# Final residual add and output transpose of the last layer moved onto the tensor engine, accumulating in all eight PSUM banks

A Trainium2 kernel in raw Bass, reviewed for correctness before it was run.

## The reference

~~~python
import jax, jax.numpy as jnp
from jax import lax
import numpy as np
D_MODEL = 1024
BATCH = 1
SEQ = 512
DEPTH = 2
HEAD_DIM = 64
FOX_HEADS = 16
SWA_Q_HEADS = 16
SWA_KV_HEADS = 2
SWA_GROUP = SWA_Q_HEADS // SWA_KV_HEADS
WINDOW = 128
BLOCK = 128
D_FF = 4 * D_MODEL
ROPE_THETA = 10000.0
NORM_EPS = 1e-6
N_MIXERS = 2
N_FOX = (DEPTH + 1) // 2
N_SWA = DEPTH // 2
FOX_IN = 3 * FOX_HEADS * HEAD_DIM + FOX_HEADS
SWA_IN = (SWA_Q_HEADS + 2 * SWA_KV_HEADS) * HEAD_DIM
kernel_name = "fox_swa_sink_hybrid_sandwich"
def rms_norm(x, g):
    xf = x.astype(jnp.float32)
    y = xf * lax.rsqrt(jnp.mean(xf * xf, axis=-1, keepdims=True) + NORM_EPS)
    return (y * g.astype(jnp.float32)).astype(x.dtype)
def rope(x, positions):
    half = HEAD_DIM // 2
    inv_freq = 1.0 / (ROPE_THETA ** (jnp.arange(0, HEAD_DIM, 2, dtype=jnp.float32) / HEAD_DIM))
    ang = positions.astype(jnp.float32)[..., None] * inv_freq
    cos = jnp.cos(ang)[:, :, None, :].astype(x.dtype)
    sin = jnp.sin(ang)[:, :, None, :].astype(x.dtype)
    x1, x2 = x[..., :half], x[..., half:]
    return jnp.concatenate([x1 * cos - x2 * sin, x2 * cos + x1 * sin], axis=-1)
def fox_attention(h, w_in, b_f, w_out):
    B, S, _ = h.shape
    nb = S // BLOCK
    hd_all = FOX_HEADS * HEAD_DIM
    proj = h @ w_in
    scale = HEAD_DIM ** -0.5
    q = proj[..., :hd_all].reshape(B, S, FOX_HEADS, HEAD_DIM) * scale
    k = proj[..., hd_all:2 * hd_all].reshape(B, S, FOX_HEADS, HEAD_DIM)
    v = proj[..., 2 * hd_all:3 * hd_all].reshape(B, S, FOX_HEADS, HEAD_DIM)
    log_f = jax.nn.log_sigmoid((proj[..., 3 * hd_all:] + b_f).astype(jnp.float32))
    c = jnp.cumsum(log_f, axis=1).transpose(0, 2, 1)
    qb = q.transpose(0, 2, 1, 3).reshape(B, FOX_HEADS, nb, BLOCK, HEAD_DIM).transpose(2, 0, 1, 3, 4)
    cq = c.reshape(B, FOX_HEADS, nb, BLOCK).transpose(2, 0, 1, 3)
    kt = k.transpose(0, 2, 1, 3)
    vt = v.transpose(0, 2, 1, 3)
    key_pos = jnp.arange(S)
    def query_block(args):
        q_blk, c_blk, i = args
        s = jnp.einsum('bhqd,bhkd->bhqk', q_blk, kt, preferred_element_type=jnp.float32)
        s = s + c_blk[..., None] - c[:, :, None, :]
        q_pos = i * BLOCK + jnp.arange(BLOCK)
        s = jnp.where(key_pos[None, :] <= q_pos[:, None], s, -jnp.inf)
        p = jax.nn.softmax(s, axis=-1).astype(vt.dtype)
        return jnp.einsum('bhqk,bhkd->bhqd', p, vt)
    o = lax.map(query_block, (qb, cq, jnp.arange(nb)))
    o = o.transpose(1, 0, 3, 2, 4).reshape(B, S, hd_all)
    return o @ w_out
def swa_sink_attention(h, positions, w_in, sinks, w_out):
    B, S, _ = h.shape
    nb = S // BLOCK
    qd = SWA_Q_HEADS * HEAD_DIM
    kvd = SWA_KV_HEADS * HEAD_DIM
    proj = h @ w_in
    scale = HEAD_DIM ** -0.5
    q = rope(proj[..., :qd].reshape(B, S, SWA_Q_HEADS, HEAD_DIM), positions) * scale
    k = rope(proj[..., qd:qd + kvd].reshape(B, S, SWA_KV_HEADS, HEAD_DIM), positions)
    v = proj[..., qd + kvd:].reshape(B, S, SWA_KV_HEADS, HEAD_DIM)
    q = q.reshape(B, nb, BLOCK, SWA_KV_HEADS, SWA_GROUP, HEAD_DIM)
    k = k.reshape(B, nb, BLOCK, SWA_KV_HEADS, HEAD_DIM)
    v = v.reshape(B, nb, BLOCK, SWA_KV_HEADS, HEAD_DIM)
    def band(t):
        prev = jnp.pad(t, ((0, 0), (1, 0), (0, 0), (0, 0), (0, 0)))[:, :-1]
        return jnp.concatenate([prev, t], axis=2)
    kb, vb = band(k), band(v)
    s = jnp.einsum('bnqhgd,bnshd->bhgnqs', q, kb, preferred_element_type=jnp.float32)
    qi = jnp.arange(BLOCK)[:, None]
    kj = jnp.arange(2 * BLOCK)[None, :]
    diff = qi + BLOCK - kj
    in_window = (diff >= 0) & (diff < WINDOW)
    key_exists = (jnp.arange(nb)[:, None, None] > 0) | (kj >= BLOCK)[None]
    mask = in_window[None] & key_exists
    s = jnp.where(mask, s, -jnp.inf)
    sink = sinks.astype(jnp.float32).reshape(SWA_KV_HEADS, SWA_GROUP)[None, :, :, None, None, None]
    m = jnp.maximum(jnp.max(s, axis=-1, keepdims=True), sink)
    e = jnp.exp(s - m)
    denom = jnp.sum(e, axis=-1, keepdims=True) + jnp.exp(sink - m)
    p = (e / denom).astype(vb.dtype)
    o = jnp.einsum('bhgnqs,bnshd->bnqhgd', p, vb).reshape(B, S, qd)
    return o @ w_out
def squared_relu_mlp(h, w_up, w_down):
    return jnp.square(jax.nn.relu(h @ w_up)) @ w_down
def setup_inputs(seed: int = 0) -> dict:
    key = jax.random.key(seed)
    ks = jax.random.split(key, 14)
    f32 = jnp.float32
    nrm = lambda k, shape, s: jax.random.normal(k, shape, f32) * s
    return {
        "x": nrm(ks[0], (BATCH, SEQ, D_MODEL), 1.0),
        "positions": jnp.broadcast_to(jnp.arange(SEQ, dtype=jnp.int32)[None, :], (BATCH, SEQ)),
        "fox_w_in": nrm(ks[1], (N_FOX, D_MODEL, FOX_IN), D_MODEL ** -0.5),
        "fox_b_f": 3.0 + nrm(ks[2], (N_FOX, FOX_HEADS), 1.0),
        "fox_w_out": nrm(ks[3], (N_FOX, FOX_HEADS * HEAD_DIM, D_MODEL), (FOX_HEADS * HEAD_DIM) ** -0.5),
        "swa_w_in": nrm(ks[4], (N_SWA, D_MODEL, SWA_IN), D_MODEL ** -0.5),
        "swa_sinks": nrm(ks[5], (N_SWA, SWA_Q_HEADS), 0.5),
        "swa_w_out": nrm(ks[6], (N_SWA, SWA_Q_HEADS * HEAD_DIM, D_MODEL), (SWA_Q_HEADS * HEAD_DIM) ** -0.5),
        "norm_pre_mix": 1.0 + nrm(ks[7], (DEPTH, D_MODEL), 0.02),
        "norm_post_mix": 1.0 + nrm(ks[8], (DEPTH, D_MODEL), 0.02),
        "norm_pre_ffn": 1.0 + nrm(ks[9], (DEPTH, D_MODEL), 0.02),
        "norm_post_ffn": 1.0 + nrm(ks[10], (DEPTH, D_MODEL), 0.02),
        "mlp_w_up": nrm(ks[11], (DEPTH, D_MODEL, D_FF), D_MODEL ** -0.5),
        "mlp_w_down": nrm(ks[12], (DEPTH, D_FF, D_MODEL), D_FF ** -0.5),
    }
def reference(x, positions, fox_w_in, fox_b_f, fox_w_out, swa_w_in, swa_sinks, swa_w_out,
              norm_pre_mix, norm_post_mix, norm_pre_ffn, norm_post_ffn, mlp_w_up, mlp_w_down):
    for i in range(DEPTH):
        j = i // N_MIXERS
        h = rms_norm(x, norm_pre_mix[i])
        if i % N_MIXERS == 0:
            h = fox_attention(h, fox_w_in[j], fox_b_f[j], fox_w_out[j])
        else:
            h = swa_sink_attention(h, positions, swa_w_in[j], swa_sinks[j], swa_w_out[j])
        x = x + rms_norm(h, norm_post_mix[i])
        h = rms_norm(x, norm_pre_ffn[i])
        h = squared_relu_mlp(h, mlp_w_up[i], mlp_w_down[i])
        x = x + rms_norm(h, norm_post_ffn[i])
    return x
_drawn_inputs = setup_inputs
def setup_inputs(seed=0):
    import zlib
    import numpy as np
    out = dict(_drawn_inputs(seed))
    spreads = {}
    factors = {'swa_sinks': 7.165, 'norm_post_mix': 3.006, 'norm_pre_ffn': 3.299, 'norm_post_ffn': 10.1}
    for name, (base, spread) in spreads.items():
        noise = np.random.default_rng([zlib.crc32(name.encode()), seed]).standard_normal(out[name].shape)
        drawn = base * np.exp(spread * noise) if base else spread * noise
        out[name] = __import__('jax').numpy.asarray(drawn.astype(out[name].dtype))
    for name, factor in factors.items():
        out[name] = (out[name] * factor).astype(out[name].dtype)
    return out
~~~

## The kernel before

This version passed the check below.

Parts that the change does not touch are left out, as marked.

~~~python
from contextlib import ExitStack
import numpy as np
import concourse.bass as bass
from concourse import mybir
F32 = mybir.dt.float32
F32R = mybir.dt.float32r
I32 = mybir.dt.int32
ALU = mybir.AluOpType
ACT = mybir.ActivationFunctionType
AX_X = mybir.AxisListType.X
P = 128
SEQ = 512
D = 1024
D_FF = 4096
HD = 64
HEADS = 16
KV_HEADS = 2
GROUP = HEADS // KV_HEADS
NB = SEQ // P
KT = D // P
PAIRS = HEADS // 2
QD = HEADS * HD
KVD = KV_HEADS * HD
FOX_IN = 3 * QD + HEADS
EPS = 1e-6
SCALE = HD ** -0.5
NEG = -1e30
ROPE_THETA = 10000.0
RING = 4
RAW = 2
MLP_AHEAD = 2
FIRST_SPLITS = (3, 6)
AHEAD = RING - 1
F_CHUNK = 16
CHUNKS = D_FF // P // F_CHUNK
HALVES = F_CHUNK // KT
W_FOX = 0
W_FOX_OUT = W_FOX + 1 + 3 * PAIRS
W_MLP = [W_FOX_OUT + KT, 0]
MLP_TILES = CHUNKS * (F_CHUNK + KT * HALVES)
W_SWA = W_MLP[0] + MLP_TILES
W_SWA_OUT = W_SWA + 2 + PAIRS
W_MLP[1] = W_SWA_OUT + KT
W_END = W_MLP[1] + MLP_TILES
G_FOX = 0
G_FOX_OUT = G_FOX + 1 + 3 * PAIRS
G_MLP = [G_FOX_OUT + KT, 0]
MLP_GROUPS = CHUNKS * (F_CHUNK + KT)
G_SWA = G_MLP[0] + MLP_GROUPS
G_SWA_OUT = G_SWA + 2 + PAIRS
G_MLP[1] = G_SWA_OUT + KT
EARLY = 6
TABLE_SLOT = HEADS - 1
FOX_OFF = [0, 128, 384, 768]
FOX_PT = [0, 512, 896, 1152]
FOX_P = 1280
SWA_P = NB * 2 * P
DIRECT = 2
DVE_SCALES = 1
# ... lines 60 to 68 left out
def trunk(nc, x, positions, fox_w_in, fox_b_f, fox_w_out, swa_w_in, swa_sinks, swa_w_out,
          norm_pre_mix, norm_post_mix, norm_pre_ffn, norm_post_ffn, mlp_w_up, mlp_w_down, out):
    with ExitStack() as ctx:
        def sb(name, shape, dt=F32):
            return ctx.enter_context(nc.sbuf_tensor(name, shape, dt))
        def sem(name):
            return ctx.enter_context(nc.semaphore(name))
# ... lines 76 to 87 left out
        tmp = sb("tmp", [P, 4, SEQ])
        rstd = sb("rstd", [P, SEQ])
        sq_sum = sb("sq_sum", [P, SEQ])
        cos_t = sb("cos_t", [P, SEQ])
        sin_t = sb("sin_t", [P, SEQ])
        ident = sb("ident", [P, P])
        ones = sb("ones", [P, P])
        ident_r = sb("ident_r", [P, P], F32R)
        masks = sb("masks", [P, 6 * P], F32R)
        gains = sb("gains", [P, 4, 2, KT])
        freq_row = sb("freq_row", [1, P])
        freq = sb("freq", [P, 1])
# ... lines 100 to 108 left out
        rden = sb("rden", [P, 2, NB])
        o_hi, o_lo = act[:, 0:8, :], act[:, 8:16, :]
        u_hi, u_lo = act[:, 0:F_CHUNK, :], act[:, F_CHUNK:2 * F_CHUNK, :]
        y_flat = yT[:, :, :].rearrange("p k t -> p (k t)")
        prob = [y_flat[:, h * FOX_P:(h + 1) * FOX_P] for h in range(2)]
        swa_prob = [y_flat[:, h * SWA_P:(h + 1) * SWA_P] for h in range(2)]
        rope = [y_flat[:, (5 + i) * SEQ:(6 + i) * SEQ] for i in range(3)]
        unrotated = [tmp[:, 1, :], tmp[:, 2, :]]
        swapped = [rope[0], tmp[:, 3, :]]
        x_in = y_flat.rearrange("p (b d) -> p b d", b=NB)
        mask_src = xT[:, KT - 2:KT, :].rearrange("p k t -> p (k t)")[:, 0:6 * P]
        def fox_ops(p, side):
            s = 16 + 8 * (p % 2) + 4 * side
            return act[:, s, :], act[:, s + 1, :], act[:, s + 2, :], act[:, s + 3, :]
        def swa_q(p, side):
            s = 16 + 3 * (p % 2)
            return act[:, s + side, :], act[:, s + 2, :]
        def swa_q_low(p):
            return act[:, 22 + p % 2, :]
        k_rotated = y_flat[:, 2 * SWA_P:2 * SWA_P + SEQ]
        def swa_k(kv, side):
            return act[:, 24 + kv, :], act[:, 26 + 2 * kv + side, :]
        def fox_scaled(p):
            return (tmp[:, 1, :], tmp[:, 2, :]) if p else (y_flat[:, 0:SEQ], y_flat[:, SEQ:2 * SEQ])
        def half(side):
            return slice(HD * side, HD * side + HD)
        def bank(name):
            return ctx.enter_context(nc.psum_tensor(name, [P, SEQ], F32))
        acc = [bank(f"acc{i}") for i in range(2)]
        logit = [bank(f"logit{i}") for i in range(2)]
        mlp_acc = acc + logit
        trans = [bank(f"trans{i}") for i in range(2)]
        mix = [bank(f"mix{i}") for i in range(2)]
        x_banks = [mix[0], acc[0], acc[1], mix[1], logit[0], logit[1], trans[0], trans[1]]
        c_dram = nc.dram_tensor("c_scratch", (HEADS, 2, SEQ), F32R).ap()
        raw_landed = [sem(f"raw_landed{i}") for i in range(RAW)]
        whi_done = sem("whi_done")
        wlo_done = sem("wlo_done")
        used = sem("used")
        acc_free = sem("acc_free")
        x_landed = [sem(f"x_landed{b}") for b in range(NB)]
        gain0_landed = sem("gain0_landed")
        small_landed = sem("small_landed")
        pos_landed = sem("pos_landed")
        pool_step = sem("pool_step")
        ident_done = sem("ident_done")
        const_done = sem("const_done")
        mask_done = sem("mask_done")
        freq_t = sem("freq_t")
        freq_done = sem("freq_done")
        angle_done = sem("angle_done")
        table_done = sem("table_done")
        xt_ready = sem("xt_ready")
        x_done = sem("x_done")
        sq_done = sem("sq_done")
        stat_done = sem("stat_done")
        xsq_done = sem("xsq_done")
        ssq_done = sem("ssq_done")
        eps_set = sem("eps_set")
        r0_step = sem("r0_step")
        rstd_done = sem("rstd_done")
        hh_done = sem("hh_done")
        h_done = sem("h_done")
        yn_done = sem("yn_done")
        dve_step = sem("dve_step")
        squared = sem("squared")
        uhi_done = sem("uhi_done")
# ... lines 176 to 226 left out
        FOX_S, FOX_T = HEADS * NB, PAIRS * 7
        SWA_T0 = FOX_T + 1
        @block.sync
        def _(sp):
# ... lines 231 to 270 left out
            for k in range(KT):
                sp.wait_ge(fin_done, k + 1)
                sp.dma_start(outr[k], yT[:, k, :].rearrange("p (b f) -> p b f", b=NB)).then_inc(stored, 16)
            sp.wait_ge(stored, 16 * KT)
        @block.gpsimd
# ... lines 276 to 370 left out
        def _(pe):
            def project(n, g, rhs_hi, rhs_lo, k0=0, k1=KT, first=True, last=True, rhs_ready=None, starts=True,
                        looped=False, rw=0, rg=0):
                if k0 == 0 and starts:
# ... lines 375 to 385 left out
                return mm
            def finish(mm):
                mm.then_inc(used, 1)
            def of(t):
                return lambda k: t[:, k, :]
# ... lines 391 to 394 left out
            def post_stat(norm):
                pe.wait_ge(ssq_done, (norm // 2 + 1) * (KT - 2))
                nc.tensor.matmul(mix[norm % 2][:, :], ones[:, :], rstd[:, :], start=True,
                                 stop=False).then_inc(stat_done, 1)
                pe.wait_ge(sq_done, (norm + 1) * KT)
                nc.tensor.matmul(mix[norm % 2][:, :], ones[:, :], tmp[:, (KT - 1) % 2, :], start=False,
                                 stop=True).then_inc(stat_done, 1)
            pe.wait_ge(ident_done, 1)
            for b in range(NB):
                pe.wait_ge(x_landed[b], 16)
                for k in range(KT):
                    mm = nc.tensor.transpose(x_banks[k][:, b * P:(b + 1) * P], x_in[:, b, k * P:(k + 1) * P],
                                             ident[:, :])
                    if b == NB - 1:
                        mm.then_inc(xt_ready, 1)
            def x_stat(norm):
                pe.wait_ge(xsq_done, norm // 2 * (KT - 2))
                nc.tensor.matmul(mix[norm % 2][:, :], ones[:, :], sq_sum[:, :], start=True,
                                 stop=False).then_inc(stat_done, 1)
                pe.wait_ge(sq_done, (norm + 1) * KT)
                nc.tensor.matmul(mix[norm % 2][:, :], ones[:, :], tmp[:, (KT - 1) % 2, :], start=False,
                                 stop=True).then_inc(stat_done, 1)
            def first_tiles(n, g, norm, count):
                for k in range(KT):
# ... lines 419 to 427 left out
                if norm > 0:
                    x_stat(norm)
            pe.wait_ge(x_done, 3)
            first_tiles(W_FOX, G_FOX, 0, 1)
            pe.wait_ge(const_done, 1)
            nc.tensor.transpose(mix[1][:, 0:1], freq_row[0:1, :], ident[0:1, 0:1]).then_inc(freq_t, 1)
            def fox_proj(pair, k0, k1):
                if pair == PAIRS:
# ... lines 436 to 443 left out
            def fox_logits(hd, qb):
# ... lines 445 to 461 left out
                nc.tensor.matmul(s[:, qs], ident_r[:, :], masks[:, P:2 * P], start=False,
                                 stop=True).then_inc(s_ready, 1)
            def fox_transposes(hd, i):
                j = fox_t(hd, i)
# ... lines 466 to 469 left out
                for kb in ((0,), (1,), (2, 3))[i]:
                    for qb in range(kb, NB):
                        c = FOX_OFF[qb] + kb * P
                        mm = nc.tensor.transpose(trans[j % 2][:, at:at + P], prob[hd % 2][:, c:c + P], ident[:, :])
                        at += P
                mm.then_inc(t_ready, 1)
            def value_transposes(j, ready, count):
                pe.wait_ge(ready, count)
                if j >= 2:
                    pe.wait_ge(t_free, j - 1)
                for b in range(NB):
                    mm = nc.tensor.transpose(trans[j % 2][:, b * P:(b + 1) * P], tmp[:, 0, b * P:(b + 1) * P],
                                             ident[:, :])
                mm.then_inc(t_ready, 1)
            def fox_mix(hd):
                p = hd // 2
# ... lines 486 to 489 left out
                for kb in range(NB):
                    n = (NB - kb) * P
                    pt = slice(FOX_PT[kb], FOX_PT[kb] + n)
                    for v, t in ((v_hi, pt_hi), (v_hi, pt_lo), (v_lo, pt_hi)):
                        mm = nc.tensor.matmul(o[:, kb * P:SEQ], v[:, p % 2, kb, :], t[:, pt],
                                              start=(kb == 0 and v is v_hi and t is pt_hi),
                                              stop=(kb == NB - 1 and v is v_lo))
                mm.then_inc(pv_done, 1)
            def steps(at, n):
                end = min(at + n, 3 * KT * PAIRS)
# ... lines 500 to 589 left out
            def swa_logits(hd, i):
# ... lines 591 to 605 left out
                for e in range(2):
# ... lines 607 to 611 left out
                    mm = nc.tensor.matmul(to, q2[:, qs], k2[:, ks], start=False, stop=e == 1)
                mm.then_inc(s_ready, 1)
            def swa_t(hd, i):
                return SWA_T0 + 2 * hd + i
            def swa_transposes(hd, i):
# ... lines 617 to 621 left out
                for e in range(2):
                    kb = 2 * i + e
                    for own, qb in ((1, kb), (0, kb + 1)):
                        if qb < NB:
                            c = qb * 2 * P + own * P
                            at = e * 2 * P + (1 - own) * P
                            mm = nc.tensor.transpose(trans[j % 2][:, at:at + P], swa_prob[hd % 2][:, c:c + P], ident[:, :])
                mm.then_inc(t_ready, 1)
            def swa_mix(hd):
                pe.wait_ge(t_free, swa_t(hd, 1) + 1)
                pe.wait_ge(o_done, HEADS + hd - 1)
                o = mix[hd % 2]
                for kb in range(NB):
                    n = P * min(2, NB - kb)
                    for v, t in ((v_hi, pt_hi), (v_hi, pt_lo), (v_lo, pt_hi)):
                        mm = nc.tensor.matmul(o[:, kb * P:kb * P + n], v[:, 0, kb, :], t[:, kb * 2 * P:kb * 2 * P + n],
                                              start=(kb == 0 and v is v_hi and t is pt_hi), skip_group_check=True,
                                              stop=(kb == NB - 1 and v is v_lo))
                mm.then_inc(pv_done, 1)
            swa_proj(0, 0, KT)
            value_transposes(FOX_T, v_scaled, 1)
            swa_proj(1, 0, KT)
            swa_proj(2, 0, 4)
            swa_logits(0, 0)
            swa_logits(0, 1)
            swa_proj(2, 4, KT)
            for h in range(HEADS):
                pair, k0 = h // 2 + 3, h % 2 * 4
                nxt = h + 1 < HEADS
                out_steps = h >= HEADS - 2
                k_out = 3 * (h - HEADS + 2)
                def swa_early(k):
                    if out_steps:
                        for o in range(2):
                            early_out(W_SWA_OUT, G_SWA_OUT, HEADS, k, o)
                swa_proj(pair, k0, k0 + 1)
                if nxt:
                    swa_logits(h + 1, 0)
                swa_proj(pair, k0 + 1, k0 + 2)
                if nxt:
                    swa_logits(h + 1, 1)
                if h >= 1:
                    swa_mix(h - 1)
                swa_early(k_out)
                swa_transposes(h, 0)
                swa_proj(pair, k0 + 2, k0 + 3)
                swa_early(k_out + 1)
                swa_transposes(h, 1)
                swa_proj(pair, k0 + 3, k0 + 4)
                swa_early(k_out + 2)
            swa_mix(HEADS - 1)
            out_proj(W_SWA_OUT, G_SWA_OUT, 5, HEADS)
            mlp(1, 6)
            for k in range(KT):
                pe.wait_ge(x_done, KT * 4 + k + 1)
                if k >= 2:
                    pe.wait_ge(fin_done, k - 1)
                for b in range(NB):
                    mm = nc.tensor.transpose(trans[k % 2][:, b * P:(b + 1) * P], xT[:, k, b * P:(b + 1) * P],
                                             ident[:, :])
                mm.then_inc(fin_ready, 1)
        @block.scalar
        def _(sc):
            def split(n, r=0):
                if n >= W_END:
                    return
                sc.wait_ge(raw_landed[n % RAW], 16 * (n // RAW + 1) + r * (16 // RAW))
                if n >= RING:
                    sc.wait_ge(used, n - RING + 1 + r)
                nc.scalar.activation(w_hi[:, n % RING, :, :], w_raw[:, n % RAW, :, :], ACT.Copy).then_inc(whi_done, 1)
            def squares(norm, k, src, ready, count):
                sc.wait_ge(ready, count)
                to = tmp[:, k % 2, :]
                if norm % 2:
                    if k == 0:
                        to = rstd[:, :]
                    elif k >= 3:
                        sc.wait_ge(ssq_done, norm // 2 * (KT - 2) + k - 2)
                elif norm == 0:
                    if k >= 2:
                        sc.wait_ge(stat_done, k - 1)
                elif k == 0:
                    to = sq_sum[:, :]
                elif k >= 3:
                    sc.wait_ge(xsq_done, (norm // 2 - 1) * (KT - 2) + k - 2)
                nc.scalar.activation(to, src, ACT.Square).then_inc(sq_done, 1)
            def root(norm):
                sc.wait_ge(stat_done, stats_before(norm + 1))
                if norm == 0:
                    sc.wait_ge(eps_set, 1)
                nc.scalar.activation(tmp[:, 3, :], mix[norm % 2][:, :], ACT.Ln, scale=1.0 / D,
                                     bias=eps[:, 0:1]).then_inc(r0_step, 1)
                sc.wait_ge(r0_step, 2 * norm + 1)
                nc.scalar.activation(tmp[:, 3, :], tmp[:, 3, :], ACT.Exp, scale=-0.5).then_inc(r0_step, 1)
            def pre_tiles(kind, layer, norm, n=0, ahead=0, splits=()):
                i = norm // 2
                for k in range(KT):
                    sc.wait_ge(x_done, i * KT + k + 1)
                    nc.scalar.activation(h_hi[:, k, :], xT[:, k, :], ACT.Copy,
                                         scale=gains[:, kind, layer, k:k + 1]).then_inc(hh_done, 1)
                    squares(norm, k, xT[:, k, :], x_done, i * KT + k + 1)
                    if k in splits:
                        split(1 + splits.index(k))
                for i in range(ahead):
                    split(n + i)
                root(norm)
            nc.scalar.preload_act_table_set("natural_log_exp_and_others")
            with nc.allow_non_contiguous_dma(reason="small vectors, feature-major"):
                for i, g in enumerate((norm_pre_mix, norm_post_mix, norm_pre_ffn, norm_post_ffn)):
                    for layer in range(2):
                        sc.dma_start(gains[:, i, layer, :], g[layer].rearrange("(k p) -> p k", p=P)).then_inc(
                            gain0_landed if i == layer == 0 else small_landed, 16)
                sc.wait_ge(ident_done, 1)
# ... lines 735 to 737 left out
            nc.scalar.activation(ident_r[:, :], ident[:, :], ACT.Copy)
            nc.scalar.activation(masks[:, :], mask_src, ACT.Copy).then_inc(mask_done, 1)
            split(0)
            sc.wait_ge(gain0_landed, 16)
# ... lines 742 to 769 left out
            def high_v(j, slot):
                sc.wait_ge(t_ready, j + 1)
                nc.scalar.activation(v_hi[:, slot, :, :].rearrange("p b n -> p (b n)"), trans[j % 2][:, :],
                                     ACT.Copy).then_inc(vh_done, 1)
            def high_t(j, at, n, free):
                sc.wait_ge(t_ready, j + 1)
                if free:
                    sc.wait_ge(pv_done, free)
                nc.scalar.activation(pt_hi[:, at:at + n], trans[j % 2][:, 0:n], ACT.Copy).then_inc(th_done, 1)
            def fox_high_t(hd, i):
                high_t(fox_t(hd, i), FOX_PT[i], (512, 384, 384)[i], hd)
            def high_o(hd, rows):
                p, side = divmod(hd % HEADS, 2)
                sc.wait_ge(pv_done, hd + 1)
                nc.scalar.activation(o_hi[half(side), p, :], mix[hd % 2][rows, :], ACT.Copy).then_inc(oh_done, 1)
            fox_high_q(0)
            split(W_FOX + RING)
# ... lines 787 to 869 left out
            def swap_first(g, i):
                sc.wait_ge(used, g + 1 + W_SWA - G_SWA)
                if i == 1:
                    sc.wait_ge(rstd_done, 5)
                elif i == 2:
                    sc.wait_ge(rope_done, 1)
# ... lines 876 to 879 left out
            def unrotated_copy(g, i):
                sc.wait_ge(used, g + 1 + W_SWA - G_SWA)
                if i >= DIRECT + 3:
                    sc.wait_ge(swap_landed[i % 2], 64 * ((i - 3) // 2))
                nc.scalar.activation(unrotated[i % 2], acc[g % 2][:, :], ACT.Copy).then_inc(rot_done, 1)
            def swa_high_k(kv):
                sc.wait_ge(rope_done, 1)
# ... lines 887 to 890 left out
            def swa_high_q(p):
                sc.wait_ge(rope_done, 2 + p)
                if p < DIRECT:
                    for side in range(2):
                        nc.scalar.activation(swa_q(p, side)[0][half(side), :], rope[2][half(side), :], ACT.Copy,
                                             scale=SCALE)
                nc.scalar.activation(swa_q(p, 0)[1], rope[2], ACT.Copy, scale=SCALE).then_inc(hi_done, 1)
            def swa_scale(hd):
                sc.wait_ge(rden_done, hd + 1)
# ... lines 900 to 903 left out
            def swa_exp(hd, i):
# ... lines 905 to 909 left out
                for e in range(2):
                    qb = 2 * i + e
                    last = nc.scalar.activation(swa_prob[hd % 2][:, qb * 2 * P:(qb + 1) * 2 * P],
                                                logit[j % 2][:, e * 2 * P:(e + 1) * 2 * P], ACT.Exp,
                                                bias=nmax[:, hd % 2, qb:qb + 1],
                                                accum_out=rsum[:, hd % 2, qb:qb + 1])
# ... lines 916 to 929 left out
            split(W_SWA + 1 + RING)
            swa_exp(0, 0)
            swa_high_q(1)
            swa_exp(0, 1)
            split(W_SWA + 2 + RING)
            split(W_SWA + 3 + RING)
            swa_scale(0)
            for h in range(HEADS):
                even, p = h % 2 == 0, h // 2
                nxt, rotates = h + 1 < HEADS, p + 2 < PAIRS
                if even and rotates:
                    unrotated_copy(G_SWA + 2 + p + 2, 3 + p)
                if nxt:
                    swa_exp(h + 1, 0)
                if not even and p + 3 < PAIRS:
                    split(W_SWA + 4 + p + RING)
                if h >= 1:
                    high_o(HEADS + h - 1, half((h - 1) // GROUP))
                if not even and rotates:
                    swa_high_q(p + 2)
                swa_high_t(h, 0)
                if nxt:
                    swa_exp(h + 1, 1)
                swa_high_t(h, 1)
                if nxt:
                    swa_scale(h + 1)
                if h == 0:
                    swa_high_k(1)
            high_o(2 * HEADS - 1, half(1))
            out_proj(1, W_SWA_OUT, G_SWA_OUT, 5)
            mlp(1, 6)
            for k in range(KT):
                sc.wait_ge(fin_ready, k + 1)
                nc.scalar.activation(yT[:, k, :], trans[k % 2][:, :], ACT.Copy).then_inc(fin_done, 1)
        @block.vector
        def _(ve):
            steps = [0]
            def own(ins):
                steps[0] += 1
                ins.then_inc(dve_step, 1)
                ve.wait_ge(dve_step, steps[0])
            f32 = lambda ap: ap.bitcast(F32)
            def split(n, r=0):
                if n >= W_END:
                    return
                ve.wait_ge(whi_done, n + 1 + r)
                nc.vector.tensor_tensor(w_lo[:, n % RING, :, :], w_raw[:, n % RAW, :, :],
                                        f32(w_hi[:, n % RING, :, :]), ALU.subtract).then_inc(wlo_done, 1)
            def root(norm, n=None):
                ve.wait_ge(r0_step, 2 * norm + 1)
                own(nc.vector.tensor_scalar(tmp[:, 2, :], mix[norm % 2][:, :], -0.5 / D, -0.5 * EPS, ALU.mult, ALU.add))
                if n is not None:
                    split(n)
                ve.wait_ge(r0_step, 2 * norm + 2)
                own(nc.vector.tensor_tensor(tmp[:, 2, :], tmp[:, 2, :], tmp[:, 3, :], ALU.mult))
                own(nc.vector.tensor_tensor(tmp[:, 2, :], tmp[:, 2, :], tmp[:, 3, :], ALU.mult))
                nc.vector.scalar_tensor_tensor(rstd[:, :], tmp[:, 2, :], 1.5, tmp[:, 3, :], ALU.add,
                                               ALU.mult).then_inc(rstd_done, 1)
                ve.wait_ge(rstd_done, norm + 1)
            def add_squares(norm, k):
                if 1 <= k <= KT - 2:
                    if k >= 2:
                        ve.wait_ge(ssq_done, norm // 2 * (KT - 2) + k - 1)
                    ve.wait_ge(sq_done, norm * KT + k + 1)
                    nc.vector.tensor_tensor(rstd[:, :], rstd[:, :], tmp[:, k % 2, :], ALU.add).then_inc(ssq_done, 1)
            def scaled_y(kind, layer, k, before):
                if k >= 2:
                    ve.wait_ge(x_done, before + k - 1)
                nc.vector.scalar_tensor_tensor(tmp[:, 2 + k % 2, :], yT[:, k, :], gains[:, kind, layer, k:k + 1],
                                               rstd[:, :], ALU.mult, ALU.mult).then_inc(yn_done, 1)
            def add_y(k, count):
                ve.wait_ge(yn_done, count)
                nc.vector.tensor_tensor(xT[:, k, :], xT[:, k, :], tmp[:, 2 + k % 2, :], ALU.add).then_inc(x_done, 1)
            def low_h(kind, layer, k, base):
                ve.wait_ge(hh_done, base + k + 1)
                nc.vector.scalar_tensor_tensor(h_lo[:, k, :], xT[:, k, :], gains[:, kind, layer, k:k + 1],
                                               f32(h_hi[:, k, :]), ALU.mult, ALU.subtract).then_inc(h_done, 1)
            def post_pre(kind, layer, norm, kind2, layer2):
                root(norm)
                base, before = (norm + 1) // 2 * KT, norm // 2 * KT
                def low(k):
                    if kind2 >= 0:
                        low_h(kind2, layer2, k, base)
                scaled_y(kind, layer, 0, base)
                for k in range(KT):
                    if k + 1 < KT:
                        scaled_y(kind, layer, k + 1, base)
                    add_y(k, before + k + 1)
                    if k >= 1:
                        low(k - 1)
                low(KT - 1)
            def gates():
                r = slice(P - 32, P)
                z, e, u, c = (tmp[r, i, :] for i in (1, 3, 0, 2))
                ve.wait_ge(used, W_FOX + 1)
                nc.vector.tensor_tensor(z, acc[G_FOX % 2][r, :], rstd[r, :], ALU.mult).then_inc(acc_free, 1)
                ve.wait_ge(acc_free, G_FOX + 1)
                own(nc.vector.tensor_scalar(z, z, b_f[r, 0:1], None, ALU.add))
                nc.vector.scalar_tensor_tensor(e, z, -1.0, z, ALU.mult, ALU.min).then_inc(gate_step, 1)
                fox_scale(0, 0)
                ve.wait_ge(gate_act, 1)
                own(nc.vector.tensor_scalar(u, e, 1.0, None, ALU.add))
                own(nc.vector.scalar_tensor_tensor(e, u, -1.0, e, ALU.add, ALU.subtract))
                nc.vector.memset(c, 0.0).then_inc(gate_step, 1)
                ve.wait_ge(gate_act, 2)
                own(nc.vector.tensor_tensor(u, u, e, ALU.subtract))
                own(nc.vector.scalar_tensor_tensor(z, z, 0.0, u, ALU.min, ALU.subtract))
                own(nc.vector.tensor_tensor_scan(e, z, c, 0.0, ALU.add, ALU.add))
                own(nc.vector.tensor_copy(pt_hi[r, 0:SEQ], e))
                nc.vector.tensor_tensor(pt_lo[r, 0:SEQ], e, f32(pt_hi[r, 0:SEQ]), ALU.subtract).then_inc(c_done, 1)
            def low_q(src, q1, high, end):
                for side in range(2):
                    last = nc.vector.scalar_tensor_tensor(q1[side][half(1 - side), :], src[half(side), :], SCALE,
                                                          f32(high[side][half(side), :]), ALU.mult, ALU.subtract)
                last.then_inc(end, 1)
            def fox_scale(p, i):
                ve.wait_ge(used, W_FOX + 2 + 3 * p + i)
                if p >= 2:
                    ve.wait_ge(qk_done, 2 * p - 1 + i)
                nc.vector.tensor_tensor(fox_scaled(p)[i], acc[(G_FOX + 1 + 3 * p + i) % 2][:, :], rstd[:, :],
                                        ALU.mult).then_inc(acc_free, 1)
            def fox_low_q(p):
                ve.wait_ge(hi_done, 2 * p + 1)
                q1 = [fox_ops(p, s)[0] for s in range(2)]
# ... lines 1054 to 1061 left out
            def fox_value(p):
                ve.wait_ge(used, W_FOX + 4 + 3 * p)
                nc.vector.tensor_tensor(tmp[:, 0, :], acc[(G_FOX + 3 + 3 * p) % 2][:, :], rstd[:, :],
                                        ALU.mult).then_inc(acc_free, 1)
            def value_copy(n, g):
                ve.wait_ge(used, n + 1)
                nc.vector.tensor_copy(tmp[:, 0, :], acc[g % 2][:, :]).then_inc(acc_free, 1)
            def low_v(j, slot, i):
                ve.wait_ge(vh_done, i + 1)
                nc.vector.tensor_tensor(v_lo[:, slot, :, :].rearrange("p b n -> p (b n)"), trans[j % 2][:, :],
                                        f32(v_hi[:, slot, :, :].rearrange("p b n -> p (b n)")),
                                        ALU.subtract).then_inc(t_free, 1)
            def low_t(i, j, at, n):
                ve.wait_ge(th_done, i + 1)
                nc.vector.tensor_tensor(pt_lo[:, at:at + n], trans[j % 2][:, 0:n], f32(pt_hi[:, at:at + n]),
                                        ALU.subtract).then_inc(t_free, 1)
            def fox_low_t(hd, i):
# ... lines 1079 to 1086 left out
            def fox_max(hd, qb):
                j = hd * NB + qb
                ve.wait_ge(s_ready, j + 1)
                nc.vector.reduce_max(nmax[:, hd % 2, qb:qb + 1], logit[j % 2][:, 0:(qb + 1) * P], AX_X,
                                     negate=True).then_inc(max_done, 1)
            def fox_norm(hd):
                ve.wait_ge(exp_done, (hd + 1) * NB)
# ... lines 1094 to 1113 left out
            def rotate_cos(g, i):
                ve.wait_ge(rot_done, i + 1)
                if i >= 1:
                    ve.wait_ge(rope_done, i)
                nc.vector.tensor_tensor(rope[1], acc[g % 2][:, :], cos_t[:, :], ALU.mult).then_inc(acc_free, 1)
            def rotate_sin(i):
                if i > DIRECT:
# ... lines 1121 to 1141 left out
            def out_proj(w0, g0, norm):
                for o in range(KT):
                    split(w0 + o + AHEAD)
                    ve.wait_ge(used, w0 + o + 1)
                    nc.vector.tensor_copy(yT[:, o, :], acc[(g0 + o) % 2][:, :]).then_inc(acc_free, 1)
                    add_squares(norm, o - 1)
            def mlp(layer, norm):
                n, g = W_MLP[layer], G_MLP[layer]
                for c in range(CHUNKS):
                    def hidden(j, r=0):
# ... lines 1152 to 1155 left out
                        nc.vector.scalar_tensor_tensor(tmp[:, j % 2, :], group_bank(g + j)[:, :], 0.0, rstd[:, :],
                                                       ALU.max, ALU.mult).then_inc(acc_free, 1)
                        ve.wait_ge(squared, i + 1 + r)
                        nc.vector.tensor_tensor(u_lo[:, j + r, :], tmp[:, 2 + j % 2, :], f32(u_hi[:, j + r, :]),
# ... lines 1160 to 1171 left out
                    if c < CHUNKS - 1:
                        with ve.Fori(0, KT // RING) as it:
                            r = it * RING
                            for o in range(RING):
                                for hf in range(HALVES):
                                    split(n + o * HALVES + hf + AHEAD, r * HALVES)
                                ve.wait_ge(used, n + (o + 1) * HALVES + r * HALVES)
                                nc.vector.tensor_copy(yT[:, o + r, :], group_bank(g + o)[:, :]).then_inc(acc_free, 1)
                    else:
                        for o in range(KT):
# ... lines 1182 to 1213 left out
            for k in range(KT):
                ve.wait_ge(xt_ready, k + 1)
                if k == 0:
                    ve.wait_ge(mask_done, 1)
                nc.vector.tensor_copy(xT[:, k, :], x_banks[k][:, :]).then_inc(x_done, 1)
                if k == 0:
                    split(0)
# ... lines 1221 to 1286 left out
            mlp(0, 3)
            post_pre(3, 0, 3, 0, 1)
            ve.wait_ge(stat_done, stats_before(5))
            value_copy(W_SWA, G_SWA)
            root(4)
            ve.wait_ge(table_done, 1)
            own(nc.vector.tensor_tensor(cos_t[:, :], cos_t[:, :], rstd[:, :], ALU.mult))
            rotate_cos(G_SWA + 1, 0)
            nc.vector.tensor_tensor(tmp[:, 0, :], tmp[:, 0, :], rstd[:, :], ALU.mult).then_inc(v_scaled, 1)
            split(W_SWA + AHEAD)
            own(nc.vector.tensor_tensor(sin_t[:, :], sin_t[:, :], rstd[:, :], ALU.mult))
            rotate_sin(0)
            rotate_cos(G_SWA + 2, 1)
# ... lines 1300 to 1310 left out
            split(W_SWA + 2 + RING)
            swa_norm(0)
            split(W_SWA + 3 + RING)
            for h in range(HEADS):
                even, p = h % 2 == 0, h // 2
                nxt, rotates = h + 1 < HEADS, p + 2 < PAIRS
                if nxt:
                    swa_max(h + 1, 0)
                if even and rotates:
                    rotate_cos(G_SWA + 2 + p + 2, 3 + p)
                if not even and rotates:
                    rotate_sin(3 + p)
                if nxt:
                    swa_max(h + 1, 1)
                if h >= 1:
                    low_o(HEADS + h - 1, half((h - 1) // GROUP))
                if not even and rotates:
                    swa_low_q(p + 2)
                swa_low_t(h, 0)
                swa_low_t(h, 1)
                if nxt:
                    swa_norm(h + 1)
                if h == 0:
                    swa_low_k(1, 2 * PAIRS + 4, k_done)
                if not even and p + 3 < PAIRS:
                    split(W_SWA + 4 + p + RING)
            low_o(2 * HEADS - 1, half(1))
            out_proj(W_SWA_OUT, G_SWA_OUT, 5)
            post_pre(1, 1, 5, 2, 1)
            for i in range(MLP_AHEAD):
                split(W_MLP[1] + AHEAD + i)
            root(6)
            mlp(1, 7)
            post_pre(3, 1, 7, -1, -1)
_INS = ["x", "positions", "fox_w_in", "fox_b_f", "fox_w_out", "swa_w_in", "swa_sinks", "swa_w_out",
        "norm_pre_mix", "norm_post_mix", "norm_pre_ffn", "norm_post_ffn", "mlp_w_up", "mlp_w_down"]
def kernel(**inputs):
    import numpy as _np
    import concourse.bacc as _bacc
    from concourse import mybir as _mybir
    from concourse.bass_utils import run_bass_kernel_spmd as _run
    nc = _bacc.Bacc("TRN2", target_bir_lowering=False, num_devices=1)
    arrays, args = {}, []
    for name in _INS:
        a = _np.ascontiguousarray(inputs[name])
        arrays[f"in_{name}_dram"] = a
        args.append(nc.dram_tensor(f"in_{name}_dram", a.shape, _mybir.dt.from_np(a.dtype), kind="ExternalInput").ap())
    args.append(nc.dram_tensor("out_0_dram", (1, SEQ, D), F32, kind="ExternalOutput").ap())
    trunk(nc, *args)
    r = _run(nc, [arrays], core_ids=[0])
    return r.results[0]["out_0_dram"]
~~~

## The change

The last residual `x + rms_norm(h)` used to be formed on the vector engine in `xT`, then transposed tile by tile through the two `trans` banks. The new version lets the tensor engine do the add. While the last norm's statistics are still being finished, it multiplies the `xT` tiles by the identity into eight separate banks. It then accumulates the scaled `yT` tiles onto them as `yn_done` rises. This removes eight vector adds and the two-bank ping-pong from the tail, and the scalar engine evacuates each bank straight into `yT` for the store.

~~~diff
--- before.py
+++ after.py
@@ -138,8 +138,9 @@
         logit = [bank(f"logit{i}") for i in range(2)]
         mlp_acc = acc + logit
         trans = [bank(f"trans{i}") for i in range(2)]
         mix = [bank(f"mix{i}") for i in range(2)]
+        out_banks = acc + logit + trans + mix
         x_banks = [mix[0], acc[0], acc[1], mix[1], logit[0], logit[1], trans[0], trans[1]]
         c_dram = nc.dram_tensor("c_scratch", (HEADS, 2, SEQ), F32R).ap()
         raw_landed = [sem(f"raw_landed{i}") for i in range(RAW)]
         whi_done = sem("whi_done")
@@ -672,14 +673,18 @@
             swa_mix(HEADS - 1)
             out_proj(W_SWA_OUT, G_SWA_OUT, 5, HEADS)
             mlp(1, 6)
             for k in range(KT):
-                pe.wait_ge(x_done, KT * 4 + k + 1)
-                if k >= 2:
-                    pe.wait_ge(fin_done, k - 1)
+                if k == KT - 1:
+                    pe.wait_ge(rstd_done, 8)
                 for b in range(NB):
-                    mm = nc.tensor.transpose(trans[k % 2][:, b * P:(b + 1) * P], xT[:, k, b * P:(b + 1) * P],
-                                             ident[:, :])
+                    nc.tensor.matmul(out_banks[k][:, b * P:(b + 1) * P], xT[:, k, b * P:(b + 1) * P], ident[:, :],
+                                     start=True, stop=False, skip_group_check=True)
+            for k in range(KT):
+                pe.wait_ge(yn_done, KT * 3 + k + 1)
+                for b in range(NB):
+                    mm = nc.tensor.matmul(out_banks[k][:, b * P:(b + 1) * P], yT[:, k, b * P:(b + 1) * P],
+                                          ident[:, :], start=False, stop=True, skip_group_check=True)
                 mm.then_inc(fin_ready, 1)
         @block.scalar
         def _(sc):
             def split(n, r=0):
@@ -959,9 +964,9 @@
             out_proj(1, W_SWA_OUT, G_SWA_OUT, 5)
             mlp(1, 6)
             for k in range(KT):
                 sc.wait_ge(fin_ready, k + 1)
-                nc.scalar.activation(yT[:, k, :], trans[k % 2][:, :], ACT.Copy).then_inc(fin_done, 1)
+                nc.scalar.activation(yT[:, k, :], out_banks[k][:, :], ACT.Copy).then_inc(fin_done, 1)
         @block.vector
         def _(ve):
             steps = [0]
             def own(ins):
@@ -1006,19 +1011,16 @@
                                                f32(h_hi[:, k, :]), ALU.mult, ALU.subtract).then_inc(h_done, 1)
             def post_pre(kind, layer, norm, kind2, layer2):
                 root(norm)
                 base, before = (norm + 1) // 2 * KT, norm // 2 * KT
-                def low(k):
-                    if kind2 >= 0:
-                        low_h(kind2, layer2, k, base)
                 scaled_y(kind, layer, 0, base)
                 for k in range(KT):
                     if k + 1 < KT:
                         scaled_y(kind, layer, k + 1, base)
                     add_y(k, before + k + 1)
                     if k >= 1:
-                        low(k - 1)
-                low(KT - 1)
+                        low_h(kind2, layer2, k - 1, base)
+                low_h(kind2, layer2, KT - 1, base)
             def gates():
                 r = slice(P - 32, P)
                 z, e, u, c = (tmp[r, i, :] for i in (1, 3, 0, 2))
                 ve.wait_ge(used, W_FOX + 1)
@@ -1340,9 +1342,12 @@
             for i in range(MLP_AHEAD):
                 split(W_MLP[1] + AHEAD + i)
             root(6)
             mlp(1, 7)
-            post_pre(3, 1, 7, -1, -1)
+            root(7)
+            for k in range(KT):
+                nc.vector.scalar_tensor_tensor(yT[:, k, :], yT[:, k, :], gains[:, 3, 1, k:k + 1], rstd[:, :],
+                                               ALU.mult, ALU.mult).then_inc(yn_done, 1)
 _INS = ["x", "positions", "fox_w_in", "fox_b_f", "fox_w_out", "swa_w_in", "swa_sinks", "swa_w_out",
         "norm_pre_mix", "norm_post_mix", "norm_pre_ffn", "norm_post_ffn", "mlp_w_up", "mlp_w_down"]
 def kernel(**inputs):
     import numpy as _np
~~~

## The check

The check is the build for the chip, then a run in the instruction-level simulator with its race detector on. The run must end, and the outputs must be finite and agree with the reference within bounds. The ways it can end:

A. it passes
B. a data race: two accesses to the same memory (SBUF, PSUM or DRAM) that nothing orders, a PSUM bank conflict among them
C. a semaphore race: a wait that different increments can meet, or an increment or clear that is not ordered with a wait and can change what the wait sees
D. deadlock or hang: instructions wait on each other for ever, whether the build finds the cycle, the simulator stops, or the run times out
E. NaN or inf turns up in an output or on the way
F. wrong values: finite, but they differ from the reference by more than the check allows
G. a read of memory that was never written or still holds another tile's data, or an access out of bounds
H. the build refuses the kernel: no space, an operand or instruction that the hardware rules do not allow, or a check of the builder such as low-precision accumulation
I. the chip stops the program with an error

## The review, before the run

**PSUM accumulation state (least trusted).** Each of the eight banks holds four column blocks, b = 0..3, of 128 fp32 columns each, which fills the 2 KiB bank. The first pass issues, for every b, a matmul into `out_banks[k][:, b * P:(b + 1) * P]` with `start=True, stop=False, skip_group_check=True`. The second pass comes back with `start=False` and expects to add.

The Trainium skill's PSUM page says a start matmul clears the written bits of the whole bank over the quadrants it writes, not just of its own columns. It leaves the data alone. Tracing one bank:
- b=0 start: bits set on columns 0–127.
- b=1 start: whole bank cleared, then 128–255 set.
- b=2 start: whole bank cleared, then 256–383 set.
- b=3 start: whole bank cleared, then 384–511 set.

When the `yT` pass arrives, b=0, 1 and 2 find clear bits and overwrite. Only b=3 adds. Tokens 0–383 therefore leave as `rms_norm(h)` alone, with the residual `x` lost; tokens 384–511 are right.

The unchanged code shows that the simulator follows this rule. `swa_mix` starts only at `kb == 0`, on columns 0–255, and first touches columns 256–511 with `start=False`. The mix banks are reused every second head, so that passes only if the single start clears the entire bank. `skip_group_check=True` silences the group check and does nothing for the bits.

The old tail used independent transposes with nothing to accumulate, so this could not arise there. One start per bank (`start=b == 0`) would be right, since the later blocks would find clear bits, overwrite and set them.

**Size of the error.** `norm_post_ffn` is scaled by 10.1, so after layer 0 `x` is of order 10, the same order as the final normed branch. Losing it in three quarters of the tokens is far outside any tolerance, and the values stay finite.

**Bank reuse.**
- acc and logit banks: `post_stat(7)` waits `sq_done` ≥ 64, and those squares follow the evacuations into `yT`. Safe, assuming the omitted `squares` calls read `yT` as their counterparts suggest.
- trans banks: the last `swa_mix` waits `t_free`, and `low_t` waits `th_done`, so both readers are done.
- `mix[0]`: its readers in `root(6)` precede the MLP's `acc_free` counts.
- `mix[1]`: it carries norm 7's statistic. `if k == KT - 1: pe.wait_ge(rstd_done, 8)` holds the write until both the scalar and vector reads are over.

**Semaphore counts.**
- `yn_done`: three `post_pre` calls give 24 and the new loop gives 8 more. The waits `KT * 3 + k + 1` run 25..32. Exact, with the vector engine as the only incrementer.
- `x_done` now ends at 32. The largest visible remaining wait is norm 6's, 24 + 8 = 32.
- `fin_ready` and `fin_done` each reach 8. Dropping the `fin_done` wait on the PE is sound because no bank is reused.

**Deadlock.** `root(7)` depends on `post_stat(7)`, which the PE issues before the new loop. The first pass needs only `rstd_done`, and the second needs `yn_done`. No cycle.

**`xT` reads.** The last writes are norm 5's `add_y`. The PE is ordered behind them through the MLP's input waits on `hh_done`/`h_done`.

**`yT` in place.** The scalar engine's square reads are ordered before the vector write through `sq_done`, `stat_done` and `r0_step`. The scalar copy back into `yT[:, k, :]` waits `fin_ready`, raised by the last of the four matmuls that read that slice.

**Layout and dtype.** `xT_block.T @ ident` is tokens × features, the same as the transpose it replaces. All operands are fp32, as in the existing `ones` matmuls. Each output is 128 columns inside one bank.

**`post_pre` cleanup.** The remaining visible calls pass real `kind2` values, so removing the guard changes nothing.

Chances: A 3%, B 2%, C 1%, D 1%, E 1%, F 89%, G 1%, H 2%, I 0%.

Forecast: F.

## The result

The version gave wrong values.

~~~text
output 0 (1, 512, 1024): relative error 6.408e-01 (under 2e-2 is asked for); farthest at (0, 108, 231): -9.744672775268555 for 45.86542510986328
~~~

## The repair

A later version passed the same check. Against the failing version:

~~~diff
--- before.py
+++ after.py
@@ -672,19 +672,19 @@
                 swa_early(k_out + 2)
             swa_mix(HEADS - 1)
             out_proj(W_SWA_OUT, G_SWA_OUT, 5, HEADS)
             mlp(1, 6)
             for k in range(KT):
                 if k == KT - 1:
                     pe.wait_ge(rstd_done, 8)
                 for b in range(NB):
                     nc.tensor.matmul(out_banks[k][:, b * P:(b + 1) * P], xT[:, k, b * P:(b + 1) * P], ident[:, :],
-                                     start=True, stop=False, skip_group_check=True)
+                                     start=b == 0, stop=False, skip_group_check=True)
             for k in range(KT):
                 pe.wait_ge(yn_done, KT * 3 + k + 1)
                 for b in range(NB):
                     mm = nc.tensor.matmul(out_banks[k][:, b * P:(b + 1) * P], yT[:, k, b * P:(b + 1) * P],
                                           ident[:, :], start=False, stop=True, skip_group_check=True)
                 mm.then_inc(fin_ready, 1)
         @block.scalar
         def _(sc):
             def split(n, r=0):
~~~

## Why

**The fault.** The first pass of the new tail writes four column blocks into each bank:

`nc.tensor.matmul(out_banks[k][:, b * P:(b + 1) * P], xT[:, k, b * P:(b + 1) * P], ident[:, :], start=True, stop=False, skip_group_check=True)`

Every one of the four carries `start=True`. The bank is `[P, SEQ]` in fp32, so its 512 columns fill one 2 KiB bank and the four blocks share it. Per the Trainium skill's PSUM page, a starting matmul clears the written bits of the whole bank over the quadrants it writes. It leaves the data in place.

The order within one bank is therefore:
- b=0 sets the bits of columns 0–127.
- b=1 clears the bank's bits and sets columns 128–255.
- b=2 clears them and sets columns 256–383.
- b=3 clears them and sets columns 384–511.

After this pass all the `xT` data is in the bank, but only the last block has its bits set. The second pass uses `start=False`, which adds where a bit is set and overwrites where it is clear. Blocks 0, 1 and 2 are overwritten by the scaled `yT`, and only block 3 receives the sum. Three quarters of the output lose the residual.

**Against the tool's message.** The farthest element is (0, 108, 231). If a block is 128 consecutive tokens, as the attention blocking implies, token 108 lies in block 0, one of the lost ones. Feature 231 lies in k=1.

The size also fits. Take each normed branch's mean square as its gain factor squared and the branches as independent. Then `x` before the last add has a mean square of about 1 + 9 + 102 + 9 = 121, and the last branch about 102. Losing `x` in three blocks of four gives sqrt(0.75 × 121 / 223) ≈ 0.64, against the reported 6.408e-01. Losing two blocks would give about 0.52, and all four about 0.74.

**The repair.** One expression changes: `start=True` becomes `start=b == 0`. The b=0 matmul clears the bank once. Blocks 1 to 3 then find clear bits, so they overwrite and set their own. When the `yT` pass arrives, all 512 columns have their bits set and every block adds. It relies on b=0 being issued first in its bank, which the loop guarantees.

This cures the fault and does not hide it: the check compares values, and it passed. `skip_group_check=True` stands in both versions and plays no part in the cure. Nothing else in the tail differs, so the `yn_done` waits, the `rstd_done` gate on the last bank, the bank reuse and the in-place `yT` write passed unchanged.

**Not settled.** The error per block was not printed, and how the tool defines its relative error is not shown. The estimate assumes an L2 norm and independent branches.

## On a chip

Yes: the Trainium skill's PSUM page reports, as measured on trn2, that a second starting matmul in the same bank and quadrant clears the first group's bits, so the next accumulating matmul overwrites the partial sum and no error is raised. The same three blocks would lose the residual silently, provided `start=True` lowers to that flag, as the simulator's result and the one-line repair suggest; no chip run is shown.

## The review in hindsight

The review named the cause and the right letter. The deciding step was following the written bits through all four trips of b, ending in "b=0, 1 and 2 find clear bits and overwrite. Only b=3 adds."

It also tested the rule against unchanged code that already passed: `swa_mix` starts once on columns 0–255 and relies on that start for columns 256–511. That settled that the simulator clears the whole bank before anything was run. The repair it offered, `start=b == 0`, is the one that passed.

The size of the error was argued only by order of magnitude. Under an L2 norm and independent branches, the gain factors in the reference would have given about 0.64 on paper, and set beside the reported error that would also have separated three lost blocks from two or four.

## What to carry to other kernels

When several disjoint column blocks of one PSUM bank are open for accumulation at the same time, let no matmul but the first one issued in that bank and quadrant start; in the quadrants which that start wrote, the later blocks find clear bits and overwrite by themselves. A start on every block does no harm to the bits while nothing in that bank accumulates, so recheck the flags whenever independent transposes are turned into an accumulation. Trace the written bits, not only the data, from the first pass to the second; `skip_group_check=True` does not change what the bits do.
